# A change to a kernel

A Trainium2 kernel in raw Bass. Each change is traced through the code before it is run; then its result is given, and at the end why.

## The inputs

From the reference program:

~~~python
D_MODEL = 2048
BATCH = 1
SEQ = 256
DEPTH = 1
ATT_HEAD_DIM = 128
ATT_HEADS_PER_GROUP = 8
DILATION_GROUPS = ((128, 1), (512, 4), (2048, 16))
N_ATT_GROUPS = len(DILATION_GROUPS)
ATT_GROUP_WIDTH = ATT_HEADS_PER_GROUP * ATT_HEAD_DIM
ROPE_DIM = ATT_HEAD_DIM // 4
ROPE_THETA = 500000.0
ATT_BLOCK = 128
RET_HEADS = 8
RET_QK_DIM = D_MODEL // 16
RET_V_DIM = 2 * RET_QK_DIM
RET_CHUNK = 128
RET_ROT_BASE = 10000.0
N_EXPERT_GROUPS = 4
EXPERTS_PER_GROUP = 8
N_EXPERTS = N_EXPERT_GROUPS * EXPERTS_PER_GROUP
TOP_K = 2
EXPERT_HIDDEN = D_MODEL // 4
MOE_BLOCK = 128
ALPHA = (2.0 * DEPTH) ** 0.25
BETA = (8.0 * DEPTH) ** -0.25
LN_EPS = 1e-5
NEG_INF = -1e30
IN_SPLITS = (N_ATT_GROUPS * ATT_GROUP_WIDTH,) * 3 + (RET_HEADS * RET_QK_DIM,) * 2 + (RET_HEADS * RET_V_DIM,) * 2 + (D_MODEL,) * 2
IN_WIDTH = sum(IN_SPLITS)
kernel_name = "hybrid_dilated_attn_retention_hmoe_deepnorm"
_drawn_inputs = setup_inputs
def setup_inputs(seed: int = 0) -> dict:
    key = jax.random.key(seed)
    ks = jax.random.split(key, 17)
    f32 = jnp.float32
    L, D = DEPTH, D_MODEL
    nrm = lambda k, shape, scale: jax.random.normal(k, shape, f32) * scale
    return {
        "x": nrm(ks[0], (BATCH, SEQ, D), 1.0),
        "positions": jnp.broadcast_to(jnp.arange(SEQ, dtype=jnp.int32), (BATCH, SEQ)),
        "w_in": nrm(ks[1], (L, D, IN_WIDTH), D ** -0.5),
        "w_branch_attn": nrm(ks[2], (L, ATT_GROUP_WIDTH, D), ATT_GROUP_WIDTH ** -0.5),
        "w_branch_ret": nrm(ks[3], (L, RET_HEADS * RET_V_DIM, D), (RET_HEADS * RET_V_DIM) ** -0.5),
        "w_out": nrm(ks[4], (L, D, D), BETA * D ** -0.5),
        "ln1_scale": 1.0 + nrm(ks[5], (L, D), 0.02),
        "ln1_bias": nrm(ks[6], (L, D), 0.02),
        "w_group_router": nrm(ks[7], (L, D, N_EXPERT_GROUPS), D ** -0.5),
        "b_group_router": nrm(ks[8], (L, N_EXPERT_GROUPS), 0.01),
        "w_expert_router": nrm(ks[9], (L, N_EXPERT_GROUPS, D, EXPERTS_PER_GROUP), D ** -0.5),
        "b_expert_router": nrm(ks[10], (L, N_EXPERT_GROUPS, EXPERTS_PER_GROUP), 0.01),
        "w_expert_gate": nrm(ks[11], (L, N_EXPERTS, D, EXPERT_HIDDEN), D ** -0.5),
        "w_expert_up": nrm(ks[12], (L, N_EXPERTS, D, EXPERT_HIDDEN), D ** -0.5),
        "w_expert_down": nrm(ks[13], (L, N_EXPERTS, EXPERT_HIDDEN, D), BETA * EXPERT_HIDDEN ** -0.5),
        "ln2_scale": 1.0 + nrm(ks[14], (L, D), 0.02),
        "ln2_bias": nrm(ks[15], (L, D), 0.02),
    }
def setup_inputs(seed=0):
    import zlib
    import numpy as np
    out = dict(_drawn_inputs(seed))
    spreads = {}
    factors = {'b_group_router': 18.636, 'b_expert_router': 8.0, 'ln2_scale': 7.768, 'ln2_bias': 7.664}
    for name, (base, spread) in spreads.items():
        noise = np.random.default_rng([zlib.crc32(name.encode()), seed]).standard_normal(out[name].shape)
        drawn = base * np.exp(spread * noise) if base else spread * noise
        out[name] = __import__('jax').numpy.asarray(drawn.astype(out[name].dtype))
    for name, factor in factors.items():
        out[name] = (out[name] * factor).astype(out[name].dtype)
    return out
~~~

## The kernel

This version passes the check below. Parts that the changes do not touch are left out, as marked.

~~~python
import math
from contextlib import ExitStack
import numpy as np
import concourse.bass as bass
from concourse import mybir
F32 = mybir.dt.float32
F32R = mybir.dt.float32r
I32 = mybir.dt.int32
U32 = mybir.dt.uint32
ALU = mybir.AluOpType
ACT = mybir.ActivationFunctionType
AX_X = mybir.AxisListType.X
P = 128
SEQ = 256
TOK = SEQ // P
D = 2048
KD = D // P
CH = 512
DH = 128
# ... lines 20 to 22 left out
HH = HEADS // 2
# ... lines 24 to 28 left out
NE, NGRP, EPG = 32, 4, 8
HID = 512
KH = HID // P
ROWS = 32
QD = P // ROWS
QC = D // QD
ASSIGN = SEQ * 2
MORE = ASSIGN // ROWS
ALPHA = 2.0 ** 0.25
# ... lines 38 to 59 left out
RING = 4
# ... lines 61 to 79 left out
OUT = 4 * TPC
T2 = 2 * TILES
T3 = T2 + BR
T4 = T3 + OUT
# ... lines 84 to 97 left out
KQ = 8
# ... lines 99 to 101 left out
QS = KD // KQ
# ... lines 103 to 110 left out
    at = place(kind, k)
# ... lines 112 to 128 left out
CLASSES = 4
CM = SEQ // CLASSES
ROW_KEYS = SEQ + (NG - 1) * CM
KEYS = TOK * ROW_KEYS
# ... lines 133 to 137 left out
C_QS = C_TRI + P
C_KS = C_QS + 2 * TOK * HH
C_MASK = C_KS + 2 * TOK * HH
C_END = C_MASK + KEYS
R_IOTA = 0
# ... lines 143 to 145 left out
R_P = R_E + NE
R_ROW = R_P + 1
R_ID = R_ROW + 1
R_END = R_ID + P
def constants():
    t = np.arange(P)
    first = np.zeros((P, C_END), np.float32)
# ... lines 153 to 184 left out
def build(nc, x, positions, w_in, w_branch_attn, w_branch_ret, w_out, ln1_scale, ln1_bias,
# ... lines 186 to 189 left out
    def at(name, kb, shape, dtype=F32):
        return nc.alloc_sbuf_tensor_at(name, [P, *shape], dtype, offset=base + int(kb * KB) // 32 * 32)
# ... lines 192 to 200 left out
    QT = at("QT", 96, [NG, HH, SEQ])
    KTT = at("KTT", 108, [NG, HH, SEQ])
    VA = at("VA", 120, [TOK, CH])
    VC = at("VC", 124, [CLASSES, CH])
    QRT = at("QRT", 132, [HH, SEQ])
    KRT = at("KRT", 136, [HH, SEQ])
# ... lines 207 to 211 left out
    NAT = at("NAT", 180, [TOK, CH])
    TH = at("TH", 184, [TOK, CH])
    SM = at("SM", 188, [KEYS])
    PT = at("PT", 192.5, [KEYS])
# ... lines 216 to 218 left out
    ON = at("ON", 203.2, [TOK, DH])
# ... lines 220 to 226 left out
    RS = at("RS", 206.85, [TOK])
    EPS = at("EPS", 207.75, [TOK])
    BST = at("BST", 206.9, [TOK, 6])
    MV = at("MV", 206.95, [TOK, 2])
# ... lines 231 to 244 left out
    MT = at("MT", 164, [KD, SEQ])
    MH = at("MH", 0, [KD, SEQ], F32R)
    ML = at("ML", 16, [KD, SEQ], F32R)
    Z = at("Z", 180, [TOK, D])
# ... lines 249 to 252 left out
    ZN = Z
    ZACC = at("ZACC", 0, [TOK, D])
    WT0 = [at(f"WT0_{c}", kb, [8 * CH]) for c, kb in enumerate((0, 24))]
    RC = at("RC", 196, [R_END])
    WR = at("WR", 199.75, [KD, NGRP + NE])
    WST = at("WST", 188, [4, NGRP, 4 * EPG])
    WSG = at("WSG", 190, [4, 4 * NGRP])
    WRB = at("WRB", 190.25, [KD, NGRP + NE])
    LSN = at("LSN", 192.55, [2, KD])
    RCC = at("RCC", 192.7, [2, NGRP + NE])
    LSB = at("LSB", 202.05, [2, KD])
    BR_B = at("BR_B", 202.2, [NGRP + NE])
# ... lines 265 to 274 stand in the diff
    VE1 = at("VE1", 202.65, [TOK])
    RSTD1 = at("RSTD1", 202.7, [TOK])
# ... lines 277 to 300 left out
    LATER = at("LATER", 41, [2, TOK, NE])
    AC = small("AC", [TOK, NE])
    CUM = small("CUM", [TOK, NE])
# ... lines 304 to 317 left out
    XE = at("XE", 16, [2, KD, ROWS])
# ... lines 319 to 329 left out
    DIAG = at("DIAG", 40, [2, 2 * TOK, P])
# ... lines 331 to 354 left out
    TOKV = at("TOKV", 202, [TOK])
# ... lines 356 to 361 left out
    OB = at("OB", 112, [TOK, D])
    LNC = at("LNC", 128, [2, QC])
    LZ = at("LZ", 132, [QC])
    PS = ctx.enter_context(nc.psum_tensor("PS", [P, 8, CH], F32))
    S0, S1, S2, TB = 4, 5, 6, 7
    PL = 2 * P
    PST, PNS = 0, NE
    def sem(name):
        return ctx.enter_context(nc.semaphore(name))
    raw_landed = [sem(f"raw_landed{i}") for i in range(RAWS)]
    hi_done, lo_done, tile_used = sem("hi_done"), sem("lo_done"), sem("tile_used")
# ... lines 373 to 398 left out
    z_norm = sem("z_norm")
    placed, diag_ready, row_sums, row_read = sem("placed"), sem("diag_ready"), sem("row_sums"), sem("row_read")
    g_max, g_exp, v_diff, v_exp, assigned, counted, val_ready, row_done, table_ready = (
        sem("g_max"), sem("g_exp"), sem("v_diff"), sem("v_exp"), sem("assigned"), sem("counted"),
# ... lines 403 to 409 stand in the diff
    tanh_done, h_ready, h_turned, ht_ready = sem("tanh_done"), sem("h_ready"), sem("h_turned"), sem("ht_ready")
    y_act, y_dve, g_ready, spread, added = (sem("y_act"), sem("y_dve"), sem("g_ready"),
                                            sem("spread"), sem("added"))
    t_landed = [sem(f"t_landed{c}") for c in range(2)]
# ... lines 414 to 427 left out
    out_slots = out.rearrange("b s (q c) -> (b s q) c", c=QC)
# ... lines 429 to 440 left out
    def load_tile(eng, tile, src):
        if tile >= RAWS:
            eng.wait_ge(tile_used, tile - RAWS + 1 + RING)
        eng.dma_start(RAW[:, tile % RAWS], src).then_inc(raw_landed[tile % RAWS], 16)
    def split_high(act, tile, i):
        act.wait_ge(raw_landed[tile % RAWS], tile // RAWS * 16 + 16)
        act.wait_ge(tile_used, tile + 1)
        act.activation(WH[:, i % RING], RAW[:, tile % RAWS], ACT.Copy).then_inc(hi_done, 1)
# ... lines 449 to 452 left out
    def multiply_last(pe, tile, i, high, low, k0, bank):
        pe.wait_ge(lo_done, tile + RING + 1)
        for t in range(TOK):
            for j in range(KT):
                hs, ls = (s[:, k0 + j, t * P:(t + 1) * P] for s in (high, low))
                wh, wl = WH[:, i % RING, j], WL[:, tile % RAWS, j]
                pe.matmul(PS[:, bank + t], hs, wh, start=False, stop=False)
                pe.matmul(PS[:, bank + t], hs, wl, start=False, stop=False)
                mm = pe.matmul(PS[:, bank + t], ls, wh, start=False, stop=j == KT - 1)
            mm.then_inc((half_summed, tile_used)[t], 1)
    def multiply_tile(pe, tile, i, high, low, k0, bank, first, last):
        pe.wait_ge(lo_done, tile + RING + 1)
        for j in range(KT):
            for t in range(TOK):
                hs, ls = (s[:, k0 + j, t * P:(t + 1) * P] for s in (high, low))
                wh, wl = WH[:, i % RING, j], WL[:, tile % RAWS, j]
                end = last and j == KT - 1
                pe.matmul(PS[:, bank + t], hs, wh, start=first and j == 0, stop=False)
                pe.matmul(PS[:, bank + t], hs, wl, start=False, stop=False)
                mm = pe.matmul(PS[:, bank + t], ls, wh, start=False, stop=end)
        mm.then_inc(tile_used, 1)
        return mm
    GU_BANK, HT_BANK, Y_BANK, XE_BANK, SPREAD = 0, 1, 2, 3, 4
# ... lines 476 to 485 stand in the diff
    @block.sync
    def _(sp):
# ... lines 488 to 495 left out
        sp.sem_inc(lo_done, RING)
        sp.sem_inc(w_landed[place(2, 0) % PAIRS][0], 16)
# ... lines 498 to 522 left out
        def load_second(item, k):
            sp.wait_ge(gu_used, item * GU + 2)
            for c in range(2):
                load_block(1, k, item, c)
        def load_down(item, k):
            q = place(2, k) % PAIRS
            sp.wait_ge(gu_used, item * GU + 2 * GU)
            sp.dma_start(W[q][:].rearrange("p u n -> p (u n)"), whole_down[:, bass.ds(item, 1), :]
                         .rearrange("p e d -> p (e d)")).then_inc(w_landed[q][0], 16)
        def load_router(m):
            if m == 0:
                sp.wait_ge(tile_used, T2 + RING)
# ... lines 535 to 553 left out
        for n in range(BR):
# ... lines 555 to 558 left out
            if n in EARLY:
                if n == 30:
                    sp.wait_ge(y_read, 4)
                else:
                    sp.wait_ge(tile_used, T2 + RING)
                kind, e, c = EARLY[n]
                load_block(kind, e, e, c)
        def load_apart(c, j0, j1):
            cols = slice(j0 * HID, j1 * HID)
            sp.dma_start(WT0[c][:, cols], (gate_w, up_w)[c][:, 0, 1, cols]).then_inc(t_landed[c], 16)
        for n in range(OUT):
            j, i = divmod(n, TPC)
            load_tile(sp, T3 + n, w_o_k[:, KT * i:KT * i + KT, j * CH:(j + 1) * CH])
            if n == 27:
                load_apart(1, 4, 8)
            if n == 12:
                sp.wait_ge(m_low, KD)
# ... lines 576 to 579 left out
            if n == 11:
                sp.wait_ge(m_turned, 8)
                sp.dma_start(RC[:], route_consts).then_inc(rc_landed, 16)
            if n in LATE:
                if n == 12:
# ... lines 585 to 599 stand in the diff
        for v, row in ((ln1_scale, 0), (ln1_bias, KD)):
            sp.dma_start(LN1R[row:row + KD], v.rearrange("l (r n) -> (l r) n", n=P)).then_inc(s1_landed, 16)
        q = place(1, 1) % PAIRS
        for part in range(4):
            if part < 3:
                sp.wait_ge(gu_part, part + 1)
            else:
                sp.wait_ge(gu_used, GU + 2)
# ... lines 608 to 613 left out
        sp.wait_ge(gu_used, 2 * GU)
# ... lines 615 to 636 left out
        sp.wait_ge(gu_used, (NE - 1) * GU)
# ... lines 638 to 642 left out
        sp.wait_ge(gu_used, (NE - 1) * GU + 2)
        for c in range(2):
            load_last(0, NE - 1, c)
        sp.wait_ge(gu_used, NE * GU)
# ... lines 647 to 681 left out
    def _(pe):
        ident = CST[:, C_ID:C_ID + P]
        pe.sem_inc(gu_used, GU)
        pe.sem_inc(d_used, UNITS - GU)
        def keep_busy(bank, count, left, right):
            for _ in range(count):
                pe.matmul(PS[:, bank], left, right, start=True, stop=True)
# ... lines 689 to 691 left out
        def turn_x(b):
            if b == 0:
                pe.wait_ge(x_first, 16)
            elif b == 1 or b % 2 == 0:
# ... lines 696 to 698 left out
            for k in (2 * b, 2 * b + 1):
                for t in range(TOK):
                    c0 = (k % 2) * SEQ + t * P
                    mm = pe.transpose(PS[:, 2 + b % X_BANKS, c0:c0 + P], XN[:, t, k * P:(k + 1) * P], ident)
# ... lines 703 to 705 left out
        keep_busy(0, 1, SM[:, 0:P], SM[:, P:P + CH])
# ... lines 707 to 711 left out
        def att_scores(half, h):
            pe.wait_ge(turn_read, half * NT + turn_index("chunk", 2 * NG - 1, 1) + 2)
            if h:
# ... lines 715 to 720 stand in the diff
                        own = slice(u * P + c * CM, u * P + (c + 1) * CM)
                        mm = pe.matmul(PS[c * CM:(c + 1) * CM, S0 + u, c0:c0 + CM], QT[:, g, h, own], KTT[:, g, h, own],
                                       start=True, stop=True)
            mm.then_inc(scored, 1)
        def att_turn(half, h):
            pe.wait_ge(exped, half * HH + h + 1)
            for n in range(KEYS // P):
                u, col = divmod(n, ROW_KEYS // P)
                mm = pe.transpose(PS[:, S0 + u, col * P:(col + 1) * P], SM[:, n * P:(n + 1) * P], ident)
            mm.then_inc(p_turned, 1)
        def att_values(half, h):
            pe.wait_ge(pt_act, half * HH + h + 1)
            pe.wait_ge(pt_dve, half * HH + h + 1)
            chunk_read(half, 3 * NG - 1)
            pe.wait_ge(v_moved, 16 * V_MOVES * (half + 1))
# ... lines 736 to 746 stand in the diff
            pe.wait_ge(turn_read, half * NT + turn_index("chunk", 3 * NG + 1, 1) + 2)
            if h == 0:
                pe.wait_ge(o_norm, half * HH + HH)
            else:
                pe.wait_ge(r_masked, half * HH + h)
            pe.matmul(PS[:, S0, 0:SEQ], KRT[:, h, 0:P], QRT[:, h, :], start=True, stop=True)
            pe.matmul(PS[:, S0, SEQ:SEQ + P], KRT[:, h, P:SEQ], QRT[:, h, P:SEQ], start=True,
                      stop=True).then_inc(r_scored, 1)
        def ret_values(half, h):
# ... lines 756 to 759 left out
            for t in range(TOK):
                for k in range(t + 1):
                    c0 = t * P if k == 0 else SEQ
                    mm = pe.matmul(PS[:, S1, t * RV:(t + 1) * RV], ST[:, c0:c0 + P],
# ... lines 764 to 775 left out
        def turn(half, n, kind, a, t):
            bank = turn_bank(kind, a, t)
            pe.wait_ge(turn_read, half * NT + n + (0 if bank == S0 else 1))
# ... lines 779 to 846 left out
        rid = RC[:, R_ID:R_ID + P]
# ... lines 848 to 866 left out
        for n in range(OUT):
# ... lines 868 to 896 left out
            if n == CC_AT:
                pe.wait_ge(zt_read, TOK)
                pe.matmul(PS[:, 6, 0:2 * NR], RC[:, R_ONE:R_ONE + P], RCC[:].rearrange("p m n -> p (m n)"),
# ... lines 900 to 902 left out
        upper, ones = RC[:, R_U:R_U + P], RC[:, R_ONE:R_ONE + P]
# ... lines 904 to 908 left out
        keep_busy(2, FILL, rid, RC[:, R_IOTA:R_IOTA + CH])
        pe.wait_ge(members, 1)
        pe.matmul(PS[:, 6, 0:2 * TOK], upper, AC[:, :, 0:2], start=True, stop=False)
        pe.matmul(PS[:, 6, 2:2 * TOK], ones, AC[:, 0, 0:2], start=False, stop=True).then_inc(ranked, 1)
# ... lines 913 to 918 left out
        def count_rows():
            pe.matmul(PS[:, 7, PST:PST + NE], ones, CUM[:, 0], start=True, stop=True)
            pe.matmul(PS[:, 7, PNS:PNS + NE], ones, AC[:, 0], start=True, stop=False)
# ... lines 922 to 955 stand in the diff
                    pe.wait_ge(w_landed[pair_q][m], 16 * ALL_LOADS[pair_q][m])
                elif m == 0:
# ... lines 958 to 970 stand in the diff
                    if isinstance(item, int) and item == 1 and q == 1 and m == 0:
                        w, at_j = (W11, j) if j < 2 else (w, j - 2)
                    mm = pe.matmul(PS[c0:c0 + ROWS, gu_bank(item)], rows[:, k, 0:ROWS],
                                   w[:, at_j * HID:(at_j + 1) * HID], start=k < 2, stop=k >= KD - 2)
                if last and q == 1 and j == 3:
# ... lines 976 to 988 stand in the diff
            for b in range(KH):
                mm = pe.transpose(PS[:, HT_BANK, b * ROWS:(b + 1) * ROWS],
                                  HB[0:ROWS].rearrange("p (c b) -> p b c", b=KH)[:, b],
                                  RC[0:ROWS, R_ID:R_ID + ROWS])
            mm.then_inc(h_turned, 1)
        def turn_hidden_more(item):
            pe.wait_ge(h_ready, item + 1)
            for b in range(KH):
                mm = pe.matmul(PS[:, HT_BANK, b * ROWS:(b + 1) * ROWS],
                               HB[0:ROWS].rearrange("p (c b) -> p b c", b=KH)[:, b],
                               RC[0:ROWS, R_ID:R_ID + ROWS], start=True, stop=True)
            mm.then_inc(h_turned, 1)
        def down(item, k4, blocks, first=False, halves=False, more=False):
            pair_q = MORE_PAIRS[2] if more else LAST_PLACES[2, item] if halves else place(2, k4) % PAIRS
            for b in blocks:
                if b == 0:
                    pe.wait_ge(ht_ready, item + 1)
                    if not first:
# ... lines 1007 to 1013 left out
                elif b == 0:
                    pe.wait_ge(w_landed[pair_q][0], item * 12 + (16 * loads_until(2, k4, (0, 1, 2)) - 12 * k4))
# ... lines 1016 to 1048 left out
        def gather_sums():
            pe.wait_ge(xe_stored, NE * QS)
# ... lines 1051 to 1066 left out
        def spread_rows(item, t, gs=GS, by_pairs=False):
# ... lines 1068 to 1072 left out
            for part, y in ((0, YH), (1, YL)):
                if t == 0 and part == 1:
                    pe.wait_ge(y_dve, item + 1)
                for m in range(QD):
                    if by_pairs and part == 0 and m % 2 == 0:
                        pe.wait_ge(added, item * 4 + 2 * t + 1 + m // 2)
                    rows = slice(m * ROWS, (m + 1) * ROWS)
# ... lines 1080 to 1083 left out
        def take(item):
            return XE[:, item % 2]
# ... lines 1086 to 1112 left out
        def spread_compact(v):
# ... lines 1114 to 1116 left out
                pe.wait_ge(ln2_low, 1)
                pe.wait_ge(y_dve, NE - 1)
            each = ROW1[LN2_AT].rearrange("p j c -> p (j c)")[:, 0:QD * P:QD]
# ... lines 1120 to 1133 stand in the diff
        pe.wait_ge(diag_ready, 1)
        for f in range(2):
            pe.matmul(PS[:, 6 + f], ones, DIAG[:, f].rearrange("p a n -> p (a n)"), start=True,
                      stop=True).then_inc(row_sums, 1)
        turn_rows(2)
        down(0, 0, range(KH), first=True)
        pe.wait_ge(h_ready, 2)
        gate_up(2, 2, 0, take(0))
        turn_hidden(1)
        gather(3)
        gate_up(2, 2, 1, take(0))
        turn_rows(3)
# ... lines 1146 to 1149 left out
        pe.matmul(PS[0:1, 6, 0:MORE], VAL[:, 0:1], rid[:, 0:MORE], start=True, stop=True)
        pe.matmul(PS[0:1, 6, MORE:MORE + 1], VAL[:, 1:2], rid[:, 0:1], start=True,
# ... lines 1152 to 1174 left out
        for i in range(NE - 7, NE - 4):
            ahead(i, i % PAIRS)
            pe.wait_ge(h_ready, i + 3)
            gate_up(i + 3, (i + 3) % PAIRS, 0, take((i + 1) % 2))
            turn_hidden(i + 2)
        spread_rows(NE - 4, 0)
        gather(NE - 1)
        gate_up(NE - 2, 2, 1, take(0))
        turn_rows(NE - 1)
# ... lines 1184 to 1190 left out
        spread_rows(NE - 3, 1, GS29, by_pairs=True)
        down(NE - 2, 2, (2, 3), halves=True)
        pe.wait_ge(xe_stored, NE * QS)
# ... lines 1194 to 1205 stand in the diff
        pe.wait_ge(lnc_ready, 2)
        keep_busy(Y_BANK, LAST_FILL, rid, ZACC[:, 0, 0:CH])
        turn_hidden(NE - 1)
# ... lines 1209 to 1211 left out
        with pe.If(n_more > 0):
# ... lines 1213 to 1217 left out
            with pe.Fori(0, MORE) as i:
                with pe.If(i < n_more):
                    pe.wait_ge(y_dve, i + NE)
                    gather(i + NE)
                    turn_rows(i + NE)
                    for q in range(QS):
                        gate_up(i + NE, 0, q, take(0), more=True)
                    turn_hidden_more(i + NE)
                    down(i + NE, 0, range(KH), more=True)
# ... lines 1227 to 1232 left out
    def _(act):
        act.sem_inc(tile_used, RING)
        act.sem_inc(sums_read, 1)
        act.sem_inc(turn_read, 1)
        def high_x(b):
            act.wait_ge(x_turned, b + 1)
            act.activation(XH[:, 2 * b:2 * b + 2].rearrange("p k n -> p (k n)"), PS[:, 2 + b % X_BANKS],
                           ACT.Copy).then_inc(x_high, 1)
        def read_chunk(half, c):
            kind, g, _, _ = CHUNKS[c]
            act.wait_ge(tile_used, half * TILES + TPC * (c + 1) + RING)
            src = PS[:, pair(half, c):pair(half, c) + 2]
            if c in NATS:
# ... lines 1246 to 1252 left out
                if kind in ("qr", "kr"):
                    c0 = (C_QS if kind == "qr" else C_KS) + half * TOK * HH
                    for t in range(TOK):
                        for h in range(HH):
                            at_s = c0 + t * HH + h
                            last = act.activation(NAT[:, t, h * DH:(h + 1) * DH], PS[:, pair(half, c) + t, h * DH:(h + 1) * DH],
                                                  ACT.Copy, scale=CST[:, at_s:at_s + 1])
                    last.then_inc(nat_ready, 1)
                else:
                    act.activation(NAT[:], src, ACT.Copy).then_inc(nat_ready, 1)
            elif kind == "va" and g == 0:
                act.activation(VA[:], src, ACT.Copy).then_inc(sums_read, 1)
            elif kind == "va":
                act.wait_ge(r_norm, half * HH)
                act.activation(VS[:, g - 1], src, ACT.Copy).then_inc(sums_read, 1)
            elif kind == "vr":
                act.activation(VR[:, g], src, ACT.Copy).then_inc(sums_read, 1)
            else:
                dst = GT[:, half:half + 1, g // 2, :, (g % 2) * CH:(g % 2 + 1) * CH]
                act.activation(dst.rearrange("p o t n -> p (o t) n"), src, ACT.Tanh,
                               scale=0.5).then_inc(sums_read, 1)
        def read_turn(half, n, kind, a, t):
# ... lines 1275 to 1278 left out
            else:
                kd, g, _, _ = CHUNKS[a]
                buf = {"qa": QT[:, g], "ka": KTT[:, g], "qr": QRT, "kr": KRT}[kd]
# ... lines 1282 to 1287 left out
            act.activation(dst, src, ACT.Copy).then_inc(turn_read, 1)
# ... lines 1289 to 1294 left out
        def att_pt(half, h):
            act.wait_ge(p_turned, half * HH + h + 1)
            act.activation(PT[:, ROW_KEYS:KEYS], PS[:, S1, 0:ROW_KEYS], ACT.Copy).then_inc(pt_act, 1)
        def ret_read(half, h):
            act.wait_ge(r_turned, half * HH + h + 1)
            act.activation(RT[:, half * 2 * HH + 2 * h:half * 2 * HH + 2 * h + 2].rearrange("p f n -> p (f n)"), PS[:, S2],
                           ACT.Copy).then_inc(r_read, 1)
        def branch_high(q):
            for k in (2 * q, 2 * q + 1):
                high, src = (OH[:, k], OT[:, k]) if k < HEADS else (RH[:, k - HEADS], RT[:, k - HEADS])
                act.activation(high, src, ACT.Copy).then_inc(b_high, 1)
# ... lines 1306 to 1334 left out
        def read_merged(j, t):
            act.wait_ge(m_turned, TOK * j + t + 1)
            act.activation(MT[:, 4 * j:4 * j + 4, t * P:(t + 1) * P],
                           PS[:, S0 + t].rearrange("p (b n) -> p b n", b=4),
                           ACT.Copy, scale=0.5).then_inc(m_read, 1)
        def merged_high(q):
            for k in (2 * q, 2 * q + 1):
                act.activation(MH[:, k], MT[:, k], ACT.Copy).then_inc(m_high, 1)
# ... lines 1343 to 1353 left out
        act.wait_ge(tile_used, T3 - NA + RING)
        act.wait_ge(m_read, 3 * TOK)
        merged_high(M_PAIRS[-1])
        for n in range(OUT):
# ... lines 1358 to 1364 left out
            if n in Z_COPY:
# ... lines 1366 to 1368 left out
                for t in range(TOK):
                    act.activation(ZTJ[t][:], PS[:, 6 + t], ACT.Copy).then_inc(zt_read, 1)
        act.wait_ge(zt_turned, 3 * TOK + 1)
        act.activation(ZT3[:, 0], PS[:, 6], ACT.Copy).then_inc(zt_read, 1)
        act.wait_ge(z_half, 1)
        act.activation(ZT3[:, 1, 0:2 * P], PS[:, 7, 0:2 * P], ACT.Copy).then_inc(zt_half, 1)
        act.wait_ge(zt_turned, 3 * TOK + 2)
        act.activation(ZT3[:, 1, 2 * P:4 * P], PS[:, 3, 2 * P:4 * P], ACT.Copy).then_inc(zt_read, 1)
        act.wait_ge(nmr_ready, 1)
        for t in range(TOK):
            act.activation(ZN[:, t], Z[:, t], ACT.Identity, bias=NMR[:, t:t + 1],
                           scale=RSTD1[:, t:t + 1]).then_inc(z_norm, 1)
# ... lines 1381 to 1384 left out
        def odd_copy(item):
            act.wait_ge(gu_used, item * GU + 2 * GU + (2 if isinstance(item, int) and item == 0 else 0))
            act.activation(GB[0:ROWS], PS[2 * ROWS:3 * ROWS, gu_bank(item)], ACT.Copy)
            act.activation(UB[0:ROWS], PS[3 * ROWS:4 * ROWS, gu_bank(item)], ACT.Copy).then_inc(odd_copied, 1)
        def hidden_tanh(item):
# ... lines 1390 to 1407 stand in the diff
            act.wait_ge(h_turned, item + 1)
            act.activation(HT[:].rearrange("p b n -> p (b n)"), PS[:, HT_BANK, 0:KH * ROWS],
                           ACT.Copy).then_inc(ht_ready, 1)
        def y_high(item, w=WROW):
            act.wait_ge(d_used, (item + 2) * (UNITS - GU))
            act.wait_ge(w_ready, item + 1)
            if not isinstance(item, int) or item:
                act.wait_ge(spread, item * 4)
            act.activation(YH[:], PS[:, Y_BANK], ACT.Copy, scale=w[:, 0:1]).then_inc(y_act, 1)
        def ahead(item, buf):
            hidden_copy(item)
            rows_copy(item + 2)
            odd_copy(item + 1)
# ... lines 1421 to 1430 stand in the diff
        with act.Fori(0, NE // 2 - 2) as i:
            ahead(2 * i + 1, 1)
            ahead(2 * i + 2, 0)
        act.wait_ge(s2_landed, 32)
        act.activation(LN2H[LN2_AT], LN2[LN2_AT], ACT.Copy).then_inc(ln2_high, 1)
        hidden_copy(NE - 3)
        rows_copy(NE - 1)
        odd_copy(NE - 2)
        hidden_tanh(NE - 2)
        rows_scaled(NE - 1, 1)
# ... lines 1441 to 1443 left out
        for v in range(2):
            act.wait_ge(lnc_spread, v + 1)
            act.activation(LNC[:, v], PS[:, Y_BANK], ACT.Copy).then_inc(lnc_ready, 1)
        act.wait_ge(gu_used, (NE + 1) * GU)
        act.activation(GB[0:ROWS], PS[2 * ROWS:3 * ROWS, GU_BANK], ACT.Copy).then_inc(gate_copied, 1)
        act.activation(UB[0:ROWS], PS[3 * ROWS:4 * ROWS, GU_BANK], ACT.Copy).then_inc(odd_copied, 1)
        act.wait_ge(tanh_ready, 1)
        act.activation(TG[0:ROWS], GSUM_H[0:ROWS], ACT.Tanh, scale=0.5).then_inc(tanh_done, 1)
# ... lines 1452 to 1464 left out
    def _(dve):
# ... lines 1466 to 1509 left out
        def rotate(half, c, step):
# ... lines 1511 to 1515 left out
            def rows(tab, a, b):
# ... lines 1517 to 1533 left out
        def att_mask(half, h):
# ... lines 1535 to 1537 left out
            for u in range(TOK):
                cols = slice(u * ROW_KEYS, (u + 1) * ROW_KEYS)
                dve.tensor_tensor_reduce(SM[:, cols], PS[:, S0 + u, 0:ROW_KEYS],
# ... lines 1541 to 1544 left out
        def att_pt(half, h):
            dve.wait_ge(p_turned, half * HH + h + 1)
            dve.tensor_copy(PT[:, 0:ROW_KEYS], PS[:, S0, 0:ROW_KEYS]).then_inc(pt_dve, 1)
            dve.reciprocal(RS[:], SUM[:])
# ... lines 1549 to 1555 stand in the diff
            tri = CST[:, C_TRI:C_TRI + P]
            dve.tensor_tensor(ST[:, 0:P], PS[:, S0, 0:P], tri, ALU.mult)
            dve.tensor_copy(ST[:, P:SEQ], PS[:, S0, P:SEQ])
            dve.tensor_tensor(ST[:, SEQ:SEQ + P], PS[:, S0, SEQ:SEQ + P], tri, ALU.mult).then_inc(r_masked, 1)
        def ret_norm(half, h):
# ... lines 1561 to 1564 left out
            for t in range(TOK):
                last = dve.bn_aggr(MV[:, t], BST[:, t])
            last.then_inc(r_stats, 1)
# ... lines 1568 to 1610 left out
        def gate_a(j):
            dve.wait_ge(tile_used, T2 + A_END[j] + 1 + RING)
            g = GT[:, j // 2, 0, :, (j % 2) * CH:(j % 2 + 1) * CH]
            dve.scalar_tensor_tensor(TH[:], g, 1.0, PS[:, 0:2], ALU.add, ALU.mult).then_inc(y_read, 1)
        def gate_b(j):
            dve.wait_ge(tile_used, T2 + R_END_AT[j] + 1 + RING)
# ... lines 1617 to 1658 left out
        def residual(j):
# ... lines 1660 to 1662 left out
            dve.wait_ge(tile_used, T3 + TPC * (j + 1) + RING)
# ... lines 1664 to 1689 left out
        for t in range(TOK):
            if t == 0:
                dve.wait_ge(half_summed, 1)
            else:
                dve.wait_ge(tile_used, T4 + RING)
# ... lines 1695 to 1746 left out
        dve.tensor_tensor(AC[:], A[:, 0], A[:, 1], ALU.add).then_inc(members, 1)
# ... lines 1748 to 1752 left out
        dve.drain()
        for t in range(TOK):
            last = dve.tensor_tensor(CUM[:, t], LATER[:, 0, 0], LATER[:, 0, 1], ALU.add)
# ... lines 1756 to 1766 stand in the diff
            for n in range(2):
                dve.tensor_tensor(PICK[:, n], src, A[:, n], ALU.mult)
            dve.drain()
# ... lines 1770 to 1772 left out
        places = PS[:, 1, PL:PL + TOK * NE].rearrange("p (t e) -> p t e", t=TOK)
        def select(at):
            for t in range(TOK):
                dve.tensor_scalar(SELF[:, t], RC[:, R_IOTA:R_IOTA + ROWS], at[:, 0, t:t + 1], None, ALU.is_equal)
            dve.drain()
            for t in range(TOK):
                dve.scalar_tensor_tensor(SEL[:, t], RC[:, R_IOTA:R_IOTA + ROWS], at[:, 1, t:t + 1],
# ... lines 1780 to 1786 stand in the diff
        dve.wait_ge(placed, 1)
        dve.wait_ge(counted, 1)
        dve.tensor_copy(START[:], PS[:, 7, PST:PST + NE])
# ... lines 1790 to 1806 left out
        dve.tensor_tensor(RANK[:], places, over_tiles(START), ALU.subtract)
# ... lines 1808 to 1841 left out
        for f, v in enumerate((YPOS, WT)):
            for n in range(2):
                for t in range(TOK):
                    last = dve.tensor_scalar(DIAG[:, f, TOK * n + t], ident, v[:, n, t:t + 1], None, ALU.mult)
        last.then_inc(diag_ready, 1)
# ... lines 1847 to 1880 left out
        def row_weights(item, wrow=WROW):
# ... lines 1882 to 1890 left out
        def row_tokens(item, gs=GS):
            dve.drain()
            dve.tensor_tensor(gs[:], HIT[:, 0], HIT[:, 1], ALU.add).then_inc(g_ready, 1)
        def y_low(item, w=WROW):
# ... lines 1895 to 1897 left out
        def add_rows(item, t):
            for n in range(2):
                dve.wait_ge(spread, item * 4 + (2 * t + n + 1))
                z = ZACC[:, t, n * 2 * QC:(n + 1) * 2 * QC].rearrange("p (m c) -> p m c", m=2)
                dve.tensor_tensor(z, PS[:, SPREAD + 2 * n:SPREAD + 2 * n + 2], z, ALU.add).then_inc(added, 1)
        def row_stats():
# ... lines 1904 to 1908 left out
            for t in range(TOK):
                last = dve.bn_aggr(MV2[:, t], BS2[:, t].rearrange("p j s -> p (j s)"))
            last.then_inc(d_stats, 1)
# ... lines 1912 to 1918 left out
        def scale_rows(j, run):
# ... lines 1920 to 1922 left out
            for t in range(TOK):
                last = dve.scalar_tensor_tensor(OB[:, t, cols], OB[:, t, cols], RSTD2[:, t:t + 1],
                                                PS[:, norm_bank(j) + 1], ALU.mult, ALU.add)
            last.then_inc(normed, 1)
# ... lines 1927 to 1929 left out
        def norm_base(j):
# ... lines 1931 to 1935 left out
            for t in range(TOK):
                last = dve.scalar_tensor_tensor(ZACC[:, t, cols], PS[:, norm_bank(j) + 1], ALPHA, ZACC[:, t, cols],
                                                ALU.mult, ALU.add)
            last.then_inc(based, 1)
# ... lines 1940 to 1942 left out
        for f, rows in enumerate((YPR, WTR)):
            dve.wait_ge(row_sums, f + 1)
            dve.tensor_copy(rows[:], PS[:, 6 + f]).then_inc(row_read, 1)
# ... lines 1946 to 1956 left out
        dve.sem_inc(added, 2)
# ... lines 1958 to 1982 left out
        for t in range(TOK):
            last = dve.tensor_scalar(TOKV[:, t:t + 1], RC[:, R_P:R_P + 1], float(QD),
                                     float(QD * (t * P - SEQ * QD)), ALU.mult, ALU.add)
        last.then_inc(slots_ready, 1)
# ... lines 1987 to 2026 left out
        with dve.If(n_more > 0):
# ... lines 2028 to 2030 left out
            dve.sem_inc(again, 1)
# ... lines 2032 to 2044 left out
            dve.sem_inc(z_more, 1)
# ... lines 2046 to 2050 left out
    def _(pool):
# ... lines 2052 to 2058 left out
        def move_values(half, g):
# ... lines 2060 to 2063 left out
            for t in range(TOK):
                rows = slice((g - 1) * CM + t * part, (g - 1) * CM + (t + 1) * part)
                pool.dma_start(VC[rows].rearrange("m r c -> m (r c)"), VS[:, g - 1, t]).then_inc(v_moved, 16)
# ... lines 2067 to 2089 left out
def kernel(**inputs):
# ... lines 2091 to 2096 left out
    first, route = constants()
# ... lines 2098 to 2105 left out
~~~

## The check

Each version is built for the chip and then run in the instruction-level simulator with its race detector on. The run must end, and the outputs must be finite and agree with the reference within bounds. A version can fail by a data race, a semaphore race, a deadlock, NaN or inf, wrong values, a read of memory that it has not written, or a refusal by the build. The simulator fills memory that was never written with NaN and refuses most reads of bytes that still belong to an earlier tile.

## Change 1, to the kernel above

~~~diff
--- before.py
+++ after.py
@@ -265,10 +265,8 @@
     SEL = at("SEL", 200.5, [TOK, ROWS])
     SELF = at("SELF", 201, [TOK, ROWS])
     XG = at("XG", 44, [QC])
-    XG0 = at("XG0", 176, [QC])
-    XG1 = at("XG1", 178, [QC])
     W11 = at("W11", 44, [2 * HID])
-    SEL1 = at("SEL1", 201.25, [TOK, ROWS])
+    SEL01 = at("SEL01", 200.5, [TOK, 2, ROWS])
     OVER = at("OVER", 43, [NE, SEQ // ROWS - 1])
     BS1 = at("BS1", 202.4, [TOK, 4, 6])
     MV1 = at("MV1", 202.6, [TOK, 2])
@@ -403,7 +401,7 @@
         sem("val_ready"), sem("row_done"), sem("table_ready"))
     sel_ready, gathered, xg_stored, xe_turned, xe_stored = (sem("sel_ready"), sem("gathered"), sem("xg_stored"),
                                                             sem("xe_turned"), sem("xe_stored"))
-    members, ranked, xe_first = sem("members"), sem("ranked"), sem("xe_first")
+    members, ranked, xe_first, first_turned = sem("members"), sem("ranked"), sem("xe_first"), sem("first_turned")
     w_landed = [[sem(f"w_landed{q}_{c}") for c in range(2)] for q in range(PAIRS)]
     gu_used, d_used, w_ready = sem("gu_used"), sem("d_used"), sem("w_ready")
     odd_copied, h_summed = sem("odd_copied"), sem("h_summed")
@@ -476,10 +474,8 @@
     SLOT_AT, JOIN_AT = KH * ROWS, KH * ROWS + P
     def gu_bank(item):
         return 6 if isinstance(item, int) and item == 0 else GU_BANK
-    def xe_bank(item):
-        return SPREAD + 1 if isinstance(item, int) and item == 1 else XE_BANK
-    def xg(item):
-        return (XG0, XG1)[item] if isinstance(item, int) and item < 2 else XG
+    def first_place(k):
+        return (XE_BANK, SPREAD + 1)[k % 2], k // 2 * 2 * ROWS
     def norm_bank(j):
         return SPREAD + 2 * (j % 2)
     block = ctx.enter_context(nc.Block())
@@ -585,15 +581,17 @@
                     sp.wait_ge(y_read, 8)
                 kind, e, c = LATE[n]
                 load_block(kind, e, e, c)
+        sp.wait_ge(tile_used, T4 - 6 + RING)
+        load_apart(0, 0, 2)
         sp.wait_ge(tile_used, T4 - 4 + RING)
-        load_apart(0, 0, 4)
+        load_apart(0, 2, 4)
         sp.dma_start(W11[:], gate_w[:, 1, 1, 0:2 * HID]).then_inc(part_landed, 16)
-        sp.wait_ge(tile_used, T4 - 1 + RING)
-        load_apart(0, 4, 7)
-        load_apart(1, 0, 3)
+        sp.wait_ge(tile_used, T4 - 2 + RING)
+        load_apart(0, 4, 6)
+        load_apart(1, 0, 2)
         sp.wait_ge(tile_used, T4 + RING)
-        load_apart(0, 7, 8)
-        load_apart(1, 3, 4)
+        load_apart(0, 6, 8)
+        load_apart(1, 2, 4)
         for c in range(2):
             load_block(0, 2, 2, c)
         sp.wait_ge(lg_sums, 4 * TOK)
@@ -715,6 +713,7 @@
                 pe.wait_ge(o_norm, half * HH + h)
             for u in range(TOK):
                 pe.matmul(PS[:, S0 + u, 0:SEQ], QT[:, 0, h, u * P:(u + 1) * P], KTT[:, 0, h], start=True, stop=True)
+            for u in range(TOK):
                 for g in range(1, NG):
                     c0 = SEQ + (g - 1) * CM
                     for c in range(P // CM):
@@ -736,11 +735,12 @@
             for u in range(TOK):
                 for k in range(TOK):
                     blk = ROW_KEYS // P * u + k
-                    pe.matmul(PS[:, S0, u * P:(u + 1) * P], PT[:, blk * P:(blk + 1) * P],
+                    pe.matmul(PS[:, S0 + u, 0:P], PT[:, blk * P:(blk + 1) * P],
                               VA[:, k, h * DH:(h + 1) * DH], start=k == 0, stop=False)
+            for u in range(TOK):
                 for c in range(P // CM):
                     c0 = (ROW_KEYS // P * u + TOK) * P + c * CM
-                    mm = pe.matmul(PS[c * CM:(c + 1) * CM, S0, u * P:(u + 1) * P], PT[:, c0:c0 + CM],
+                    mm = pe.matmul(PS[c * CM:(c + 1) * CM, S0 + u, 0:P], PT[:, c0:c0 + CM],
                                    VC[:, P // CM * u + c, h * DH:(h + 1) * DH], start=False, stop=True)
             mm.then_inc(o_done, 1)
         def ret_scores(half, h):
@@ -922,34 +922,37 @@
             pe.matmul(PS[:, 7, PNS:PNS + NE], ones, AC[:, 1], start=False, stop=True).then_inc(counted, 1)
         def gather(item):
             pe.wait_ge(sel_ready, item * TOK + TOK)
-            if isinstance(item, int) and item < 2:
-                pe.wait_ge(z_norm, TOK)
-            else:
-                pe.wait_ge(xe_stored, item * QS)
-            sel, bank = (SEL1 if isinstance(item, int) and item == 1 else SEL), xe_bank(item)
+            pe.wait_ge(xe_stored, item * QS)
             for t in range(TOK):
                 channels = ZN[:, t].rearrange("p (j c h k) -> p j h c k", j=QS, h=QD // QS, k=KQ * QS // QD)
                 for m in range(QD):
-                    mm = pe.matmul(PS[m * ROWS:(m + 1) * ROWS, bank].rearrange("p (c k) -> p c k", c=P),
-                                   sel[:, t], channels[:, m // 2, m % 2], start=t == 0, stop=t == TOK - 1)
+                    mm = pe.matmul(PS[m * ROWS:(m + 1) * ROWS, XE_BANK].rearrange("p (c k) -> p c k", c=P),
+                                   SEL[:, t], channels[:, m // 2, m % 2], start=t == 0, stop=t == TOK - 1)
             mm.then_inc(gathered, 1)
+        def gather_turned(k):
+            bank, c0 = first_place(k)
+            a = k // KQ * KQ * P + k % KQ
+            for t in range(TOK):
+                mm = pe.matmul(PS[:, bank, c0:c0 + 2 * ROWS], ZN[:, t, a:a + KQ * P - k % KQ:KQ],
+                               SEL01[:, t].rearrange("p i r -> p (i r)"), start=t == 0, stop=t == TOK - 1)
+            mm.then_inc(first_turned, 1)
         def turn_rows(item):
-            pe.wait_ge(xg_stored, item + 1)
+            pe.wait_ge(xg_stored, item - 1)
             for k in range(KD // QD):
-                mm = pe.transpose(PS[:, xe_bank(item), k * P:(k + 1) * P],
-                                  xg(item)[:].rearrange("p (c k) -> p k c", c=P)[:, k], rid)
+                mm = pe.transpose(PS[:, XE_BANK, k * P:(k + 1) * P],
+                                  XG[:].rearrange("p (c k) -> p k c", c=P)[:, k], rid)
             mm.then_inc(xe_turned, 1)
-        def gate_up(item, k4, q, rows, more=False, gathered_between=None, last=False):
-            by_place = isinstance(item, int) and item < 2 and q == 0
+        def gate_up(item, k4, q, rows, more=False, last=False, places=range(KQ)):
+            by_place = isinstance(item, int) and item < 2
             if not by_place:
                 pe.wait_ge(xe_stored, item * QS + (q + 1))
             pair_q = MORE_PAIRS[q] if more else LAST_PLACES[q, item] if last else place(q, k4) % PAIRS
             apart = isinstance(item, int) and item == 0 and q == 1
             if isinstance(item, int) and item == 1 and q == 1:
                 pe.wait_ge(part_landed, 16 * 6)
-            for m in range(2):
+            for m in range(2) if places[0] == 0 else ():
                 if apart:
-                    pe.wait_ge(t_landed[m], 16 * 3)
+                    pe.wait_ge(t_landed[m], 16 * (4, 3)[m])
                 elif more:
                     pe.wait_ge(w_landed[pair_q][m], item * 16 + 16 * (ALL_LOADS[pair_q][m] + 1 - NE))
                 elif last:
@@ -958,13 +961,13 @@
                     pe.wait_ge(w_landed[pair_q][0], item * 12 + (16 * loads_until(q, k4, (0, 1, 2)) - 12 * k4))
                 else:
                     pe.wait_ge(w_landed[pair_q][1], item * 8 + (16 * loads_until(q, k4, (0, 1)) - 8 * k4))
-            for j in range(KQ):
+            for j in places:
                 k = KQ * q + j
                 odd = j % 2
-                if by_place and j < KQ - 1:
-                    pe.wait_ge(xe_first, item * (KQ - 1) + j + 1)
+                if by_place and k < KD - 1:
+                    pe.wait_ge(xe_first, k + 1)
                 elif by_place:
-                    pe.wait_ge(xe_stored, item * QS + 1)
+                    pe.wait_ge(xe_stored, 2 * QS)
                 for m in range(2):
                     c0 = (2 * odd + m) * ROWS
                     w, at_j = WT0[m] if apart else W[pair_q][:, m], j
@@ -976,13 +979,10 @@
                     spread_norm2(2)
                     for m in range(2):
                         pe.wait_ge(late_landed[m], 16)
-                if gathered_between is not None and j % 2 and j < KQ - 1:
+                if isinstance(item, int) and item == 0 and q == 0 and odd and j < KQ - 1:
                     mm.then_inc(gu_part, 1)
-                    if j == 3:
-                        gather(gathered_between)
-                    elif j == 5:
-                        turn_rows(gathered_between)
-            mm.then_inc(gu_used, 2)
+            if places[-1] == KQ - 1:
+                mm.then_inc(gu_used, 2)
         def turn_hidden(item):
             if isinstance(item, int):
                 pe.wait_ge(h_ready, item + 1)
@@ -1120,14 +1120,20 @@
             pe.matmul(PS[:, Y_BANK], each, LN2H[LN2_AT, v], start=True, stop=False, tile_position=(ROWS, 0))
             pe.matmul(PS[:, Y_BANK], each, LN2L[LN2_AT, v], start=False, stop=True,
                       tile_position=(ROWS, 0)).then_inc(lnc_spread, 1)
-        gather(0)
+        pe.wait_ge(sel_ready, 2 * TOK)
+        pe.wait_ge(z_norm, TOK)
+        gather_turned(0)
+        gather_turned(1)
         place_rows()
-        turn_rows(0)
-        count_rows()
-        pe.wait_ge(sel_ready, 2 * TOK)
-        gate_up(0, 0, 0, take(0), gathered_between=1)
-        gate_up(1, 1, 0, take(1))
-        gate_up(0, 0, 1, take(0))
+        for k in range(KD):
+            q, j = divmod(k, KQ)
+            gate_up(0, 0, q, take(0), places=range(j, j + 1))
+            if k == 1:
+                count_rows()
+            if k + 2 < KD:
+                gather_turned(k + 2)
+            if q == 0:
+                gate_up(1, 1, 0, take(1), places=range(j, j + 1))
         gather(2)
         gate_up(1, 1, 1, take(1))
         turn_hidden(0)
@@ -1194,12 +1200,14 @@
         keep_busy(XE_BANK, 1, rid, Z[:, 0, 0:CH])
         for t in range(TOK):
             spread_rows(NE - 2, t, GS30, by_pairs=True)
+            if t == 0:
+                keep_busy(XE_BANK, 2, rid, Z[:, 0, 0:CH])
         number_slots()
         spread_compact(0)
         spread_norm2(0)
+        gate_up(NE - 1, 3, 0, take(1), last=True)
         spread_norm2(1)
         spread_compact(1)
-        gate_up(NE - 1, 3, 0, take(1), last=True)
         gather_sums()
         gate_up(NE - 1, 3, 1, take(1), last=True)
         spread_norm2(3)
@@ -1390,18 +1398,15 @@
             act.wait_ge(h_summed, item + 1)
             act.activation(TG[0:ROWS], GSUM_H[0:ROWS], ACT.Tanh, scale=0.5).then_inc(tanh_done, 1)
         def rows_copy(item):
-            act.wait_ge(gathered, item + 1)
-            act.activation(xg(item)[:], PS[:, xe_bank(item)], ACT.Copy).then_inc(xg_stored, 1)
+            act.wait_ge(gathered, item - 1)
+            act.activation(XG[:], PS[:, XE_BANK], ACT.Copy).then_inc(xg_stored, 1)
         def rows_scaled(item, buf):
-            first = isinstance(item, int) and item < 2
-            act.wait_ge(xe_turned, item + 1)
+            act.wait_ge(xe_turned, item - 1)
             for j in range(QS):
                 for k in range(KQ):
-                    if first and j == 0 and k:
-                        last.then_inc(xe_first, 1)
                     at_k = KQ * j + k
                     c0 = at_k % 4 * P + at_k // 4 * ROWS
-                    last = act.activation(XE[:, buf, at_k], PS[:, xe_bank(item), c0:c0 + ROWS], ACT.Identity,
+                    last = act.activation(XE[:, buf, at_k], PS[:, XE_BANK, c0:c0 + ROWS], ACT.Identity,
                                           bias=LSB[:, 1, at_k:at_k + 1], scale=LSB[:, 0, at_k:at_k + 1])
                 last.then_inc(xe_stored, 1)
         def hidden_copy(item):
@@ -1421,10 +1426,12 @@
             hidden_tanh(item + 1)
             rows_scaled(item + 2, buf)
             y_high(item)
-        rows_copy(0)
-        rows_scaled(0, 0)
-        rows_copy(1)
-        rows_scaled(1, 1)
+        for k in range(KD):
+            act.wait_ge(first_turned, k + 1)
+            bank, c0 = first_place(k)
+            act.activation(XE[:, :, k], PS[:, bank, c0:c0 + 2 * ROWS].rearrange("p (i r) -> p i r", i=2), ACT.Identity,
+                           bias=LSB[:, 1, k:k + 1], scale=LSB[:, 0, k:k + 1]).then_inc(
+                *((xe_first, 1) if k < KD - 1 else (xe_stored, 2 * QS)))
         odd_copy(0)
         hidden_tanh(0)
         ahead(0, 0)
@@ -1549,7 +1556,7 @@
         def att_norm(half, h):
             dve.wait_ge(o_done, half * HH + h + 1)
             for t in range(TOK):
-                last = dve.tensor_scalar(ON[:, t], PS[:, S0, t * P:(t + 1) * P], RS[:, t:t + 1], None, ALU.mult)
+                last = dve.tensor_scalar(ON[:, t], PS[:, S0 + t, 0:P], RS[:, t:t + 1], None, ALU.mult)
             last.then_inc(o_norm, 1)
         def ret_mask(half, h):
             dve.wait_ge(r_scored, half * HH + h + 1)
@@ -1756,11 +1763,11 @@
         last.then_inc(assigned, 1)
         dve.wait_ge(ranked, 1)
         for t in range(TOK):
-            dve.scalar_tensor_tensor(SEL[:, t], RC[:, R_IOTA:R_IOTA + ROWS], PS[:, 6, 2 * t:2 * t + 1],
+            dve.scalar_tensor_tensor(SEL01[:, t, 0], RC[:, R_IOTA:R_IOTA + ROWS], PS[:, 6, 2 * t:2 * t + 1],
                                      AC[:, t, 0:1].broadcast_to((P, ROWS)), ALU.is_equal,
                                      ALU.mult).then_inc(sel_ready, 1)
         for t in range(TOK):
-            dve.scalar_tensor_tensor(SEL1[:, t], RC[:, R_IOTA:R_IOTA + ROWS], PS[:, 6, 2 * t + 1:2 * t + 2],
+            dve.scalar_tensor_tensor(SEL01[:, t, 1], RC[:, R_IOTA:R_IOTA + ROWS], PS[:, 6, 2 * t + 1:2 * t + 2],
                                      AC[:, t, 1:2].broadcast_to((P, ROWS)), ALU.is_equal,
                                      ALU.mult).then_inc(sel_ready, 1)
         def pick(dst, src):
@@ -1780,7 +1787,10 @@
                                          SELF[:, t], ALU.is_equal, ALU.add).then_inc(sel_ready, 1)
         def select_next(item):
             dve.drain()
-            dve.wait_ge(gathered, item)
+            if isinstance(item, int) and item == 2:
+                dve.wait_ge(first_turned, KD)
+            else:
+                dve.wait_ge(gathered, item - 2)
             dve.tensor_scalar(YD[:], YD[:], -float(ROWS), None, ALU.add)
             dve.drain()
             select(YD)
~~~

### Trace

1. Hunks in order.
- Allocations: XG0, XG1, SEL1 go; SEL01 [TOK,2,ROWS] at 200.5 KiB, overlapping SEL.
- New semaphore first_turned.
- xe_bank, xg go; first_place(k) gives bank 3 or 5, column k//2*64.
- SP: WT0 loads re-split; tile_used thresholds, t_landed counts.
- att_scores: loop split; banks 4, 5.
- att_values: output moves to PS[:, S0+u, 0:P]; loop split.
- gather simplified; gather_turned new; turn_rows threshold; gate_up gains places; xe_first, xe_stored, t_landed, gu_part, gu_used.
- PE main: interleaved loop over k.
- PE tail: extra keep_busy on bank 3; gate_up(NE-1,3,0) moved up.
- ACT: rows_copy, rows_scaled thresholds; new loop reading banks 3/5 into XE.
- DVE: att_norm reads banks 4, 5; SEL01 writes; select_next wait.

2. SEL01. 2*2*32*4 = 512 B, 200.5 to 201.0 KiB, ending where SELF starts. All four pieces are written by DVE, each `.then_inc(sel_ready, 1)`; PE has `pe.wait_ge(sel_ready, 2 * TOK)`. Can SEL overwrite it early? select_next(2) waits `first_turned, KD`, the 16th gather_turned. Matmuls complete in program order (the Trainium skill, "TensorE: Matmul & The Clock Gate"), so all reads of SEL01 are done.

3. gather_turned operands. k=0: a=0, slice 0:1024:8, 128 columns. k=7: 7:1024:8 (7+1024-7), 128 columns. k=15: a=1031, end 2048. In bounds; channel 8c+k%8+1024*(k//8). The old path: m = k//4, j=m//2, h=m%2, channel j*1024+c*8+h*4+k%4; for k=15: 1024+8c+7. Same channel, so LSB column k still matches. Output [128,64], item 0 in columns 0:32, item 1 in 32:64; ACT's `XE[:, :, k]` is [P,2,32] in the same order. Largest c0 = 448, ending at 512. Each group is start then stop in consecutive matmuls; start clears bits only, earlier columns keep data.

4. Banks 3/5, PE against ACT. G(k) writes bank of parity k; ACT copy k reads it. Could G(k+2) write while copy k reads the same bank? Trip k runs gate_up(0,…, j) first, with `pe.wait_ge(xe_first, k + 1)`, raised on completion of copy k. Trip 0: xe_first≥1, then G(2). Trip 7: ≥8, G(9). Trip 13: ≥14, G(15). Copy k+2 waits `first_turned, k + 3`, and G(k+4) waits for it. Copy k+1 runs on the other bank. No overlap. Trip 15 waits `xe_stored, 2 * QS` = 4, given in one increment by copy 15; gather(2) waits the same 4 before writing bank 3, and copy 14 was waited at trip 14 (xe_first≥15, total 15).

5. First use of banks 3/5. Bank 3 was last read by the ACT copy into ZT3, ahead of the z_norm activations; PE waits `z_norm, TOK`, as gather(0) did. Bank 5 is now written directly after G(0), earlier than gather(1) was. Its printed last readers are read_merged and attention, long before; out-projection bank use lies in omitted lines, and Z, hence z_norm, depends on those sums.

6. Counters. gathered, xg_stored, xe_turned now start at item 2: rows_copy(2) waits gathered≥1, turn_rows(2) xg_stored≥1, rows_scaled(2) xe_turned≥1; item 31 waits 30; item 32 waits 31. select_next(3) waits gathered≥1, the reader of SEL for item 2. xe_stored: 4, then +2 per item, item*QS as before. gu_used: increments at trip 7 (item 0, then item 1), trip 15 (item 0), then gate_up(1,1,1): the old order. gu_part: j=1,3,5 for item 0, q=0: three, matching `part < 3`.

7. Interleaved accumulation. Item 0 uses bank 6, item 1 bank 0; separate banks, so `start=k < 2` does not clear the other's bits. Bank 6 start follows DVE's reads of PS[:,6] through sel_ready≥4. G writes banks 3/5 only; count_rows bank 7. place_rows is omitted; DVE reads its result from bank 1. Deadlock? place_rows and count_rows keep their order relative to `assigned`, which DVE raises before the SEL01 writes; SP's gu_part waits serve W for (1,1), needed only after the loop. gate_up(1,1,0) now waits its w_landed at trip 0, before any gu_part; that block must be issued ahead of SP's gu_part waits, and its load lines are left out.

8. t_landed. c=0: (0,2),(2,4),(4,6),(6,8) = 4 loads, wait 64. c=1: (4,8),(0,2),(2,4) = 3, wait 48. Full totals, taken at trip 8 (places[0]==0, m loop).

9. WT0 over MH/ML. A column block j is 2 KiB; an MH or ML chunk k is 1 KiB. WT0[0] at 0: (0,2) covers MH k 0–3; (2,4) k 4–7; (4,6) k 8–11; (6,8) k 12–15. WT0[1] at 24 KiB: (0,2) ML k 8–11; (2,4) ML k 12–15. KT and TPC are left out; KT*TPC = 16. Old code: T4-4 freed k 0–7, T4-1 freed k<14, T4 all. That fits KT=2, TPC=8: threshold T4-x frees 8-x tiles of the last chunk, k < 16-2x. New: T4-6 frees k<4, T4-4 k<8, T4-2 k<12, T4 all. Each load matches. With KT=2 the old T4-1 bound is tight, so no reordering of tiles is implied.

10. att_values accumulation. Bank 4+u: k=0 start, k=1, then quadrant pairs with start=False onto set bits. Separate banks make the split loop safe. Matmuls with `stop=False` then partial-partition stops keep the old flags.

11. Bank 5 as new attention output. Writers wait `pt_act` and `pt_dve`, so ACT's read of PS[:,S1] is complete. DVE att_norm reads banks 4, 5 after o_done. Next writers of bank 5: att_scores h>0 waits `o_norm, half*HH+h`, and already writes both banks. ret_scores h=0 waits `o_norm, half*HH+HH`; ret_values (S1) follows it on PE. att_scores h=0 of half 1 follows retention. turn: `turn_bank` is omitted; if an attention-output turn or chunk turn uses S1 between att_values and att_norm it would clash. The O turn consumes ON, so it needs o_norm. Chunk turns' waits are left out; this stays open.

12. Tail. Extra keep_busy on bank 3 follows `pe.wait_ge(xe_stored, NE * QS)`, ACT's last bank-3 read; same operands as its neighbour; gather_sums comes later on PE. gate_up(NE-1,3,0) carries its own xe_stored and w_landed waits. Bank 0 start: odd_copy and DVE sums of item 30 precede its down, which precedes spread_rows(NE-2). spread_norm2(1) and spread_compact(1) only move later; its weights were already required before gather_sums. W load for the last item waits gu_used, unaffected.

13. Removed XG0/XG1. XG at 44 KiB shares bytes with W11; rows_copy(2) stays after odd_copy(0), hidden_copy(0), which depends on turn_hidden(0) after gate_up(1,1,1). Order unchanged. rows_scaled(2) writes XE[0] after odd_copy(1), past item 0 and 1 matmuls.

14. Weighing. No printed line gives a certain fault. Riskiest new access: G(k+2) writing the bank ACT reads, closed by `pe.wait_ge(xe_first, k + 1)`. Remaining possibilities: a race on bank 5 or on the WT0 loads through omitted lines, then a deadlock on early w_landed. A pass is forecast.

Verdict before the run: it passes the check (chance of passing: 77 in 100).

### Result

The version passed the check. It also gave the right result on a Trainium2 chip.

## Why change 1 passed

A near version read memory that it had not written, or went out of bounds:

~~~text
RuntimeError: Attempt to read data for sbuf tensor SEL01_127 (id: 85) accessed memory that's potentially conflicting with
  - SEL_123 (line 191, 
~~~

From that version to this one:

~~~diff
--- before.py
+++ after.py
@@ -937,6 +937,4 @@
                                SEL01[:, t].rearrange("p i r -> p (i r)"), start=t == 0, stop=t == TOK - 1)
             mm.then_inc(first_turned, 1)
-            if k == KD - 1:
-                pe.sem_inc(gathered, 2)
         def turn_rows(item):
             pe.wait_ge(xg_stored, item - 1)
@@ -1401,5 +1399,5 @@
             act.activation(TG[0:ROWS], GSUM_H[0:ROWS], ACT.Tanh, scale=0.5).then_inc(tanh_done, 1)
         def rows_copy(item):
-            act.wait_ge(gathered, item + 1)
+            act.wait_ge(gathered, item - 1)
             act.activation(XG[:], PS[:, XE_BANK], ACT.Copy).then_inc(xg_stored, 1)
         def rows_scaled(item, buf):
@@ -1790,5 +1788,8 @@
         def select_next(item):
             dve.drain()
-            dve.wait_ge(gathered, item)
+            if isinstance(item, int) and item == 2:
+                dve.wait_ge(first_turned, KD)
+            else:
+                dve.wait_ge(gathered, item - 2)
             dve.tensor_scalar(YD[:], YD[:], -float(ROWS), None, ALU.add)
             dve.drain()
~~~

The riskiest place is the overlap at 200.5 KiB. `SEL` takes 256 B a partition, the first half of the 512 B of `SEL01`, which is `SEL01[:, 0]`. All 16 `gather_turned` calls read those bytes, and `select_next(2)` then overwrites them as `SEL`. The line that keeps this right is `dve.wait_ge(first_turned, KD)`. Each count comes from `mm.then_inc(first_turned, 1)` on the last matmul of a call.

The rule comes from the Trainium skill, "PSUM — Partial Sum Buffer": an increment attached to an engine instruction fires on completion, a semaphore operation run by the sequencer can fire once earlier instructions are merely dispatched, and matmuls complete in program order. A count of 16 therefore means that all 32 reads are done.

The near version had `pe.sem_inc(gathered, 2)` after the last call and `dve.wait_ge(gathered, item)`, which is 2 for item 2. That increment hangs on no matmul, so DVE could write `SEL` before PE's last reads. The message matches: a read of `SEL01_127` met bytes of `SEL_123`. It does not name the matmul; likely it is a `t == 0` matmul of a late call. That version on a chip: not run.

The passing kernel also has two printed bare increments on PE, `pe.sem_inc(gu_used, GU)` and `pe.sem_inc(d_used, UNITS - GU)`; they stand at the start of PE's stream, ahead of its matmuls, as starting counts.

The trace in hindsight. Step 2 decided it: it found the overlap of `SEL` and `SEL01` and closed it with `first_turned, KD` and in-order matmul completion.

Several steps rested on left-out lines or a guess: step 5 (earlier users of banks 3 and 5), step 7 (`place_rows`, the load behind the early `w_landed` wait), step 9 (KT=2, TPC=8 inferred from the old thresholds) and step 11 (`turn_bank`). The pass settles these for the simulated run: no deadlock at trip 0, no race reported on bank 5 or on the `WT0` loads. Step 14 ranked the bank 3/5 alternation as riskiest, while the near version broke at the overlap of step 2.

To carry over. When a change places a new buffer over an old one and another engine rewrites those bytes, check that the writer's wait is fed by an increment attached to the last reading matmul or to a later matmul or transpose, at the full count, and not by a bare `pe.sem_inc` issued after it with no explicit drain or covering wait between.
